# A change to a kernel

A Trainium2 kernel in raw Bass. Each change is traced through the code before it is run; then its result is given, and at the end why.

## The inputs

From the reference program:

~~~python
D_MODEL = 1024
BATCH = 1
SEQ = 256
DEPTH = 2
DEC_BATCH = 8
DEC_SEQ = 8
PAST_LEN = 1024
PAGE_SIZE = 128
HEAD_DIM = 64
N_MIX_HEADS = D_MODEL // HEAD_DIM
POOL_GROUPS = 4
POOL_WINDOWS = (2, 4, 8, 16)
POOL_GRP = HEAD_DIM
POOL_DIM = POOL_GROUPS * POOL_GRP
POOL_PAST = max(POOL_WINDOWS) - 1
ATT_HEADS = (N_MIX_HEADS - POOL_GROUPS) // 2
ATT_DIM = ATT_HEADS * HEAD_DIM
RET_HEADS = N_MIX_HEADS - POOL_GROUPS - ATT_HEADS
RET_DIM = RET_HEADS * HEAD_DIM
MIX_DIM = POOL_DIM + ATT_DIM + RET_DIM
IN_COLS = POOL_DIM + 3 * ATT_DIM + 4 * RET_DIM
MOBA_BLOCK = 256
MOBA_TOPK = 3
Q_BLOCK = 128
RET_CHUNK = 128
D_FF = ((8 * D_MODEL // 3 + 127) // 128) * 128
EPS = 1e-6
kernel_name = "hybrid_pool_moba_retention_step"
_drawn_inputs = setup_inputs
def setup_inputs(seed: int = 0) -> dict:
    key = jax.random.key(seed)
    ks = jax.random.split(key, 20)
    f32 = jnp.float32
    n_pages = PAST_LEN // PAGE_SIZE
    n_pool = (DEC_BATCH * n_pages * 5 + 3) // 4
    def nrm(k, shape, s):
        return jax.random.normal(k, shape, f32) * s
    page_table = jax.random.permutation(ks[6], n_pool)[:DEC_BATCH * n_pages].reshape(DEC_BATCH, n_pages).astype(jnp.int32)
    return {
        "x_prompt": nrm(ks[0], (BATCH, SEQ, D_MODEL), 1.0),
        "x_sample": nrm(ks[1], (DEC_BATCH, DEC_SEQ, D_MODEL), 1.0),
        "cache_k": nrm(ks[2], (DEPTH, n_pool, PAGE_SIZE, ATT_HEADS, HEAD_DIM), 1.0),
        "cache_v": nrm(ks[3], (DEPTH, n_pool, PAGE_SIZE, ATT_HEADS, HEAD_DIM), 1.0),
        "state_pool": nrm(ks[4], (DEPTH, DEC_BATCH, POOL_PAST, POOL_DIM), 1.0),
        "state_ret": nrm(ks[5], (DEPTH, DEC_BATCH, RET_HEADS, HEAD_DIM, HEAD_DIM), 0.1),
        "page_table": page_table,
        "norm_ffn1": 1.0 + nrm(ks[7], (DEPTH, D_MODEL), 0.02),
        "ffn1_w_in": nrm(ks[8], (DEPTH, D_MODEL, 2 * D_FF), D_MODEL ** -0.5),
        "ffn1_w_out": nrm(ks[9], (DEPTH, D_FF, D_MODEL), D_FF ** -0.5),
        "norm_mix": 1.0 + nrm(ks[10], (DEPTH, D_MODEL), 0.02),
        "w_in": nrm(ks[11], (DEPTH, D_MODEL, IN_COLS), D_MODEL ** -0.5),
        "pool_w": nrm(ks[12], (DEPTH, POOL_GROUPS, POOL_GRP, POOL_GRP), POOL_GRP ** -0.5),
        "pool_scale": 1.0 + nrm(ks[13], (DEPTH, POOL_DIM), 0.1),
        "w_out": nrm(ks[14], (DEPTH, MIX_DIM, D_MODEL), MIX_DIM ** -0.5),
        "norm_ffn2": 1.0 + nrm(ks[15], (DEPTH, D_MODEL), 0.02),
        "ffn2_w_in": nrm(ks[16], (DEPTH, D_MODEL, 2 * D_FF), D_MODEL ** -0.5),
        "ffn2_w_out": nrm(ks[17], (DEPTH, D_FF, D_MODEL), D_FF ** -0.5),
        "norm_final": 1.0 + nrm(ks[18], (D_MODEL,), 0.02),
    }
def setup_inputs(seed=0):
    import zlib
    import numpy as np
    out = dict(_drawn_inputs(seed))
    spreads = {}
    factors = {'norm_ffn1': 3.554, 'norm_final': 8.431, 'pool_scale': 4.111, 'norm_ffn2': 8.0}
    for name, (base, spread) in spreads.items():
        noise = np.random.default_rng([zlib.crc32(name.encode()), seed]).standard_normal(out[name].shape)
        drawn = base * np.exp(spread * noise) if base else spread * noise
        out[name] = __import__('jax').numpy.asarray(drawn.astype(out[name].dtype))
    for name, factor in factors.items():
        out[name] = (out[name] * factor).astype(out[name].dtype)
    return out
~~~

## The kernel

This version passes the check below. Parts that the changes do not touch are left out, as marked.

~~~python
from contextlib import ExitStack
import numpy as np
import concourse.bass as bass
from concourse import mybir
F32 = mybir.dt.float32
F32R = mybir.dt.float32r
I32 = mybir.dt.int32
ALU = mybir.AluOpType
ACT = mybir.ActivationFunctionType
AX = mybir.AxisListType.X
P = 128
D = 1024
KT = D // P
DEPTH = 2
SEQ = 256
NB, NT = 8, 8
SMP = NB * NT
TOK = SEQ + SMP
HD = 64
H = 6
HDIM = H * HD
POOL = 256
WINDOWS = (2, 4, 8, 16)
PAST = 15
PAGE = 128
PAGES = 8
PAST_LEN = PAGE * PAGES
POOL_PAGES = 80
FF = 2816
FT = FF // P
ZT = 23
EPS = 1e-6
BIG = 1.0e30
ATT_SCALE = HD ** -0.5
SLOPES = [2.0 ** (-8.0 * (h + 1) / H) for h in range(H)]
GAMMAS = [1.0 - 2.0 ** (-5.0 - h) for h in range(H)]
NORMS = 3 * DEPTH + 1
ZU, ZQA, ZKA, ZVA, ZQR, ZKR, ZVR, ZG = 0, 2, 5, 8, 11, 14, 17, 20
OUT_K = ((0, 8), (8, 15), (15, 22))
C_F1I, C_F1O, C_MIX, C_WO, C_F2I, C_F2O, C_ALL = 0, 22, 34, 46, 50, 72, 84
G_F1I, G_F1O, G_MIX, G_WO, G_F2I, G_F2O, G_ALL = 0, 22, 26, 38, 42, 64, 68
GROUPS0 = 4
def constants():
# ... lines 44 to 57 left out
    row_q = np.tile(np.arange(NT), 2 * H)
    row_h = np.tile(np.repeat(np.arange(H), NT), 2)
# ... lines 60 to 82 left out
    c["rank"] = np.tile(np.arange(1, 5, dtype=f), (2 * H * NT, 1))
# ... lines 84 to 88 left out
def build(nc, A, C, O):
    ctx = ExitStack()
    def sb(name, shape, dt=F32):
        return ctx.enter_context(nc.sbuf_tensor(name, shape, dt))
    def sem(name):
        return ctx.enter_context(nc.semaphore(name))
    with ctx:
        x = sb("x", [P, KT, TOK])
        h_hi = sb("h_hi", [P, KT, TOK], F32R)
# ... lines 98 to 101 left out
        rstd = sb("rstd", [P, TOK])
        ssq = sb("ssq", [P, 2, TOK])
        gains = sb("gains", [P, NORMS * KT + 4])
        cst = {n: sb(n, list(C[n].shape)) for n in C}
        ident, head_mean = cst["ident"], cst["head_mean"]
        ones = sb("ones", [P, P])
        eps = sb("eps", [P, 1])
        pages = sb("pages", [1, NB * PAGES], I32)
        wbd = sb("wbd", [P, 2, P])
        q_hi = sb("q_hi", [P, 480], F32R)
        q_lo = sb("q_lo", [P, 480], F32R)
        st = sb("st", [P, 32])
        ss = sb("ss", [96, 48])
        tmp = sb("tmp", [P, 2460])
        t_gate = tmp[:, 0:640].rearrange("p (a n) -> p a n", a=2)
        t_up = tmp[:, 640:1280].rearrange("p (a n) -> p a n", a=2)
# ... lines 118 to 124 left out
        def at(name, shape, dt, base, kb):
            return nc.alloc_sbuf_tensor_at(name, shape, dt, offset=base + int(kb * 1024))
# ... lines 127 to 158 left out
        x_tok = at("x_tok", [P, 3, D], F32, arena_at, 0)
        g_rows = at("g_rows", [NORMS * KT + 4, P], F32, arena_at, 14)
        y_fin = at("y_fin", [P, KT, TOK], F32, arena_at, 0)
        y_tok = at("y_tok", [P, 3, D], F32, arena_at, 14)
        ps = ctx.enter_context(nc.psum_tensor("ps", [P, 8, 512], F32))
# ... lines 164 to 167 left out
        evac_done = sem("evac_done")
# ... lines 169 to 173 left out
        gx_ready = sem("gx_ready")
        sq_done = sem("sq_done")
        ssq_done = sem("ssq_done")
        stat_done = sem("stat_done")
        std_done = sem("std_done")
        loaded = sem("loaded")
        x_loaded = sem("x_loaded")
        prep = sem("prep")
        x_tr = sem("x_tr")
        gain_tr = sem("gain_tr")
        gain_ok = sem("gain_ok")
# ... lines 185 to 204 left out
        pt2_done, pt2_evac, pv_done, ys_hi = sem("pt2_done"), sem("pt2_evac"), sem("pv_done"), sem("ys_hi")
        o_evac, ot_done = sem("o_evac"), sem("ot_done")
        stored_kv, stored_st = sem("stored_kv"), sem("stored_st")
        y_fin_ok, y_tr, y_tok_ok, stored_y = sem("y_fin_ok"), sem("y_tr"), sem("y_tok_ok"), sem("stored_y")
        waited = sem("waited")
        KV_STORES, ST_STORES, AUX_LOADS = 7, 8, 11
        def y_smp(buf, half, p):
            return buf[HD * half:HD * half + HD, 2:5, bass.ds(p * 16 + SEQ, 16)].rearrange("p f (b q) -> p b f q", b=2)
        def o_smp(half):
            return ps[HD * half:HD * half + HD, 7, 0:384].rearrange("p (b f x) -> p b f x", b=2, f=3)[:, :, :, 8 * half:8 * half + 8]
        def wait_apart(engine, semaphore, value):
            engine.wait_ge(semaphore, value)
            engine.sem_inc(waited, 1)
# ... lines 218 to 220 left out
        def _(sp_e):
            def load(src, slot, half, tiles, nk):
                sp_e.wait_ge(split_done, half * 2 + (slot + 1))
                dst = w_raw[:, slot, 0:tiles * P].rearrange("p (k c) -> p k c", k=nk)
                sp_e.dma_start(dst, src).then_inc(w_landed[slot], 16)
            def ffn_in(w, L, c0):
                with sp_e.Fori(0, FT // 2) as i:
                    for slot in range(2):
                        cols = bass.ds(i * 256 + slot * FF, 256)
                        load(w[bass.ds(L, 1), :, cols].rearrange("a (k p) c -> p (a k) c", p=P),
                             slot, L * (C_ALL // 2) + i + c0 // 2, 16, 8)
            def ffn_out(w, L, c0):
                with sp_e.Fori(0, 2) as i:
                    for g in range(2):
                        for n, (a, b) in enumerate(OUT_K):
                            c = 3 * g + n
                            src = w[bass.ds(L, 1), a * P:b * P, bass.ds(i * 512 + 256 * g, 256)]
                            load(src.rearrange("a (k p) c -> p (a k) c", p=P), c % 2,
                                 L * (C_ALL // 2) + i * 3 + (c0 + c) // 2, 2 * (b - a), b - a)
            def square(w, L, c0, at_c, slot, cols=256):
                src = w[bass.ds(L, 1), :, at_c].rearrange("a (k p) c -> p (a k) c", p=P)
                load(src, slot, c0, 8 * cols // P, 8)
            sp_e.dma_start(x_tok[:, 0:2, :], A["x_prompt"][0].rearrange("(t p) d -> p t d", p=P)).then_inc(x_loaded, 16)
            sp_e.dma_start(x_tok[0:SMP, 2, :], A["x_sample"].rearrange("b t d -> (b t) d")).then_inc(x_loaded, 16)
            sp_e.dma_start(ident[:], C["ident"]).then_inc(x_loaded, 16)
            for n, name in enumerate(("norm_ffn1", "norm_mix", "norm_ffn2")):
                for l in range(DEPTH):
                    r0 = (3 * l + n) * KT
                    sp_e.dma_start(g_rows[r0:r0 + KT, :], A[name][l].rearrange("(k p) -> k p", p=P)).then_inc(x_loaded, 16)
            sp_e.dma_start(g_rows[NORMS * KT - KT:NORMS * KT, :],
                           A["norm_final"].rearrange("(k p) -> k p", p=P)).then_inc(x_loaded, 16)
            sp_e.dma_start(g_rows[NORMS * KT:NORMS * KT + 4, :],
                           A["pool_scale"].rearrange("l (k p) -> (l k) p", p=P)).then_inc(x_loaded, 16)
            with sp_e.Fori(0, DEPTH) as L:
                half0 = L * (C_ALL // 2)
                ffn_in(A["ffn1_w_in"], L, C_F1I)
                ffn_out(A["ffn1_w_out"], L, C_F1O)
                with sp_e.Fori(0, 5) as i:
                    for slot in range(2):
# ... lines 260 to 303 left out
                    square(A["w_out"], L, half0 + (C_WO // 2 + 1), slice(512 + 256 * slot, 768 + 256 * slot), slot)
                ffn_in(A["ffn2_w_in"], L, C_F2I)
                ffn_out(A["ffn2_w_out"], L, C_F2O)
            sp_e.wait_ge(y_tok_ok, 3)
            sp_e.dma_start(O["y_prompt"][0].rearrange("(t p) d -> p t d", p=P), y_tok[:, 0:2, :]).then_inc(stored_y, 16)
            sp_e.dma_start(O["y_sample"].rearrange("b t d -> (b t) d"), y_tok[0:SMP, 2, :]).then_inc(stored_y, 16)
            sp_e.wait_ge(stored_y, 32)
            sp_e.wait_ge(stored_kv, 16 * KV_STORES * DEPTH)
            sp_e.wait_ge(stored_st, 16 * ST_STORES * DEPTH)
        @block.gpsimd
        def _(pool):
            pool.dma_start(pages[:], A["page_table"].rearrange("b n -> (b n)").unsqueeze(0)).then_inc(loaded, 16)
            for n in C:
                if n != "ident":
                    pool.dma_start(cst[n][:], C[n]).then_inc(loaded, 16)
            pool.memset(wbd[:], 0.0).then_inc(prep, 1)
            pool.memset(q_hi[:].bitcast(F32), 0.0).then_inc(prep, 1)
            pool.memset(q_lo[:].bitcast(F32), 0.0).then_inc(prep, 1)
            def add_squares(q):
                for j in range(4):
                    s = sq_slot[j % 2]
                    if j == 0:
                        wait_apart(pool, sq_done, q + (j + 1))
                        pool.tensor_copy(ssq[:], s).then_inc(ssq_done, 1)
                    else:
                        pool.drain()
                        pool.wait_ge(sq_done, q + (j + 1))
                        pool.tensor_tensor(ssq[:], ssq[:], s, ALU.add).then_inc(ssq_done, 1)
            def load_k(L, g, slot, first=False):
                if not first:
                    wait_apart(pool, kt_tr, L * 48 + g * 3 - 3)
                for j in range(4):
                    page = pool.value_load(pages[0:1, bass.ds(g * 4 + j, 1)], min_val=0, max_val=POOL_PAGES - 1)
                    pool.dma_start(kbuf[:, slot, j, :],
                                   A["cache_k"][L, page].rearrange("t h d -> t (h d)")).then_inc(k_landed[slot], 16)
            add_squares(0)
            with pool.Fori(0, DEPTH) as L:
                add_squares(L * 12 + 4)
                pool.wait_ge(chunk_used, L * C_ALL + (C_MIX + 2))
                for t in range(2):
                    for a in range(2):
# ... lines 345 to 350 left out
                pool.dma_start(pre_tok[:], A["state_pool"][L].rearrange("b t c -> (b t) c")).then_inc(aux_loaded, 16)
                wait_apart(pool, chunk_used, L * C_ALL + (C_MIX + 7))
                load_k(L, 0, 0, True)
                load_k(L, 1, 1, True)
# ... lines 355 to 397 left out
        def _(act):
            def hi_split(half, slot):
                act.wait_ge(w_landed[slot], half * 16 + 16)
                act.wait_ge(chunk_used, half * 2 + (slot + 1))
                act.activation(w_hi[:, slot, :], w_raw[:, slot, :], ACT.Copy).then_inc(hi_done, 1)
            def ffn_in(L, c0, g0, f):
                with act.Fori(0, FT // 2) as i:
                    half = L * (C_ALL // 2) + i + (c0 // 2 + 1)
                    n = f * (FT // 2) + i + 1
                    hi_split(half, 0)
                    act.wait_ge(evac_done, L * G_ALL + i * 2 + (GROUPS0 + g0 + 1))
                    act.activation(t_sil, t_gate, ACT.Silu).then_inc(silu_ready, 1)
                    hi_split(half, 1)
                    act.wait_ge(a_ready, n)
                    act.activation(act_hi[:, bass.ds(i * 2, 2), :], t_up, ACT.Copy).then_inc(a_hi, 1)
            def gx_pair(dst, norm, o, groups):
                act.wait_ge(evac_done, groups)
                for k in (2 * o, 2 * o + 1):
                    ins = act.activation(dst[:, k, :], x[:, k, :], ACT.Copy, scale=gains[:, bass.ds(norm * KT + k, 1)])
                ins.then_inc(g_hi_done, 1)
            def squares(norm, o):
                if o >= 2:
                    act.wait_ge(ssq_done, norm * 4 + (o - 1))
                act.activation(sq_slot[o % 2], x[:, 2 * o:2 * o + 2, :], ACT.Square).then_inc(sq_done, 1)
            def root(n):
                act.wait_ge(stat_done, n)
                act.activation(rstd[:], ps[:, 4, 0:TOK], ACT.Sqrt, scale=1.0 / D, bias=eps[:, 0:1]).then_inc(std_done, 1)
            def ffn_out(L, c0, g0, norm, dst, ahead):
                for g in range(4):
                    for n in range(3):
                        if n == 2:
                            gx_pair(dst, norm, g, L * G_ALL + (GROUPS0 + g0 + g + 1))
                            squares(norm, g)
                        c = 3 * g + n + 2
                        if ahead or c < 12:
                            hi_split(L * (C_ALL // 2) + (c0 + c) // 2, c % 2)
            act.wait_ge(gain_ok, 1)
            for j in range(4):
                gx_pair(h_hi, 0, j, j + 1)
                squares(0, j)
            with act.Fori(0, DEPTH) as L:
                half0 = L * (C_ALL // 2)
                norm = L * 3
                hi_split(half0, 0)
                hi_split(half0, 1)
                root(norm + 1)
                ffn_in(L, C_F1I, G_F1I, L * 2)
                ffn_out(L, C_F1O, G_F1O, norm + 1, h_hi, True)
                root(norm + 2)
                with act.Fori(0, 5) as i:
                    for slot in range(2):
                        hi_split(half0 + i + (C_MIX // 2 + 1), slot)
                hi_split(half0 + C_WO // 2, 0)
                def tokens(t):
                    n = P if t < 2 else SMP
                    for kind, bank, dst in ((0, 4, ka_tok[0:n, t, :]),
                                            (1, 5, va_tok[:, t, :] if t < 2 else v_own[:, :]),
                                            (3, 7, vr_tok[0:n, t, :])):
                        act.wait_ge(tr_done, 12 * L + (4 * t + kind + 1))
                        act.activation(dst, ps[0:n, bank, 0:HDIM], ACT.Copy).then_inc(tr_act, 1)
# ... lines 458 to 466 left out
                def exp(h):
                    s = h % 2
                    act.wait_ge(s_max, H * L + (h + 1))
                    act.activation(s_p[:, s, 0:256], s_p[:, s, 0:256], ACT.Exp, scale=ATT_SCALE, bias=st[:, 0 + 2 * s:1 + 2 * s],
                                   accum_out=st[:, 4 + 2 * s:5 + 2 * s])
                    act.activation(s_p[:, s, 256:384], s_p[:, s, 256:384], ACT.Exp, scale=ATT_SCALE, bias=st[:, 1 + 2 * s:2 + 2 * s],
                                   accum_out=st[:, 5 + 2 * s:6 + 2 * s]).then_inc(s_exp, 1)
                def att_hi(f):
                    act.wait_ge(oa_done, 3 * L + (f + 1))
                    act.activation(h_hi[:, 2 + f, 0:SEQ], ps[:, 4, 0:SEQ], ACT.Copy).then_inc(oa_hi, 1)
# ... lines 477 to 499 left out
                def or_high(f):
                    act.wait_ge(or_ready, 3 * L + (f + 1))
                    act.activation(h_hi[:, 5 + f, :], z[:, ZG + f, :], ACT.Copy).then_inc(or_hi, 1)
                def qprep(p):
                    for half in range(2):
                        for bb in range(2):
                            ins = act.activation(
                                q_hi[HD * half:HD * half + HD, :].rearrange("p (f c) -> p f c", f=3)[:, :, 8 * half + 96 * bb:8 * half + 96 * bb + 8],
                                q_smp[HD * half:HD * half + HD, :, bass.ds(p * 16 + 8 * bb, 8)], ACT.Copy)
                    ins.then_inc(qp_hi, 1)
                def kt_evac(p, i):
                    act.wait_ge(sc_done, L * 16 + p * 4 + (i + 1))
                    for f in range(3):
                        act.wait_ge(kt_tr, L * 48 + p * 12 + (3 * i + f + 1))
                        act.activation(kt_hi[:, i % 2, f, :], ps[:, 4 + f, :], ACT.Copy).then_inc(kt_hi_s, 1)
                def exps(p):
                    act.wait_ge(sm_bias, L * 4 + p + 1)
                    for n in range(5):
                        a, b = (256 * n, 256 * n + 256) if n < 4 else (PAST_LEN, PAST_LEN + SMP)
                        ins = act.activation(sp[:, a:b], sp[:, a:b], ACT.Exp, bias=ss[:, 32 + n:33 + n],
                                             accum_out=ss[:, 40 + n:41 + n])
                    ins.then_inc(sm_exp, 1)
                def probs_evac(p):
                    act.wait_ge(pt2_done, L * 8 + p * 2 + 2)
                    act.activation(pt_s[:, 0:5, :], ps[:, 3, 0:480].rearrange("p (n c) -> p n c", c=96), ACT.Copy).then_inc(pt2_evac, 1)
                    act.wait_ge(pt2_done, L * 8 + p * 2 + 3)
                    act.activation(pt_s[:, 5:8, :], ps[:, 2, 0:288].rearrange("p (n c) -> p n c", c=96), ACT.Copy)
                    act.activation(pt_s[0:SMP, 8, :], ps[0:SMP, 2, 288:384], ACT.Copy).then_inc(pt2_evac, 1)
                def out_evac(p, bb):
                    act.wait_ge(pv_done, L * NB + p * 2 + (bb + 1))
                    act.activation(o_tok[:, bb, :], ps[0:48, (7, 3)[bb], 0:HDIM], ACT.Copy).then_inc(o_evac, 1)
                def y_high(p):
                    act.wait_ge(ot_done, L * 4 + p + 1)
                    for half in range(2):
                        ins = act.activation(y_smp(h_hi, half, p), o_smp(half), ACT.Copy)
                    ins.then_inc(ys_hi, 1)
# ... lines 536 to 571 left out
                    hi_split(half0 + (C_WO // 2 + 1 + g // 2), g % 2)
                root(norm + 3)
                ffn_in(L, C_F2I, G_F2I, L * 2 + 1)
                ffn_out(L, C_F2O, G_F2O, norm + 3, h_hi, False)
            root(NORMS)
            for t in range(3):
                n = P if t < 2 else SMP
                for j in range(2):
                    act.wait_ge(y_tr, 2 * t + j + 1)
                    ins = act.activation(y_tok[0:n, t, 512 * j:512 * j + 512], ps[0:n, 2 * t + j, :], ACT.Copy)
                ins.then_inc(y_tok_ok, 1)
        @block.vector
        def _(dve):
            def lo_split(half, slot):
                dve.wait_ge(hi_done, half * 2 + (slot + 1))
                dve.tensor_tensor(w_lo[:, slot, :], w_raw[:, slot, :], w_hi[:, slot, :].bitcast(F32),
                                  ALU.subtract).then_inc(split_done, 1)
            def gx_pair(hi, lo, norm, o):
                dve.wait_ge(g_hi_done, norm * 4 + (o + 1))
                for k in (2 * o, 2 * o + 1):
                    ins = dve.scalar_tensor_tensor(out=lo[:, k, :], in0=x[:, k, :], scalar=gains[:, bass.ds(norm * KT + k, 1)],
                                                   in1=hi[:, k, :].bitcast(F32), op0=ALU.mult, op1=ALU.subtract)
                ins.then_inc(gx_ready, 1)
            def invert(n):
                dve.wait_ge(std_done, n)
                dve.reciprocal(rstd[:], rstd[:])
                dve.drain()
            def ffn_in(L, c0, g0, f):
                with dve.Fori(0, FT // 2) as i:
                    half = L * (C_ALL // 2) + i + (c0 // 2 + 1)
                    n = f * (FT // 2) + i + 1
                    dve.wait_ge(chunk_used, L * C_ALL + i * 2 + (c0 + 3))
                    dve.tensor_tensor(t_gate, ps[:, 0:2, 0:TOK], bc2(rstd[:]), ALU.mult).then_inc(evac_done, 1)
                    lo_split(half, 0)
                    dve.drain()
                    dve.wait_ge(chunk_used, L * C_ALL + i * 2 + (c0 + 4))
                    dve.tensor_tensor(t_up, ps[:, 2:4, 0:TOK], bc2(rstd[:]), ALU.mult).then_inc(evac_done, 1)
                    dve.drain()
                    dve.wait_ge(silu_ready, n)
                    dve.tensor_tensor(t_up, t_up, t_sil, ALU.mult).then_inc(a_ready, 1)
                    lo_split(half, 1)
                    dve.wait_ge(a_hi, n)
                    dve.tensor_tensor(act_lo[:, bass.ds(i * 2, 2), :], t_up, act_hi[:, bass.ds(i * 2, 2), :].bitcast(F32),
                                      ALU.subtract).then_inc(act_ready, 1)
            def add_to_x(L, g, chunks, scale):
                dve.wait_ge(chunk_used, L * C_ALL + (chunks + 2))
                b = 2 * (g % 2)
                dve.scalar_tensor_tensor(out=x[:, 2 * g:2 * g + 2, :], in0=ps[:, b:b + 2, 0:TOK], scalar=scale,
                                         in1=x[:, 2 * g:2 * g + 2, :], op0=ALU.mult, op1=ALU.add).then_inc(evac_done, 1)
                dve.drain()
            def ffn_out(L, c0, norm, ahead):
                for g in range(4):
                    for n in range(3):
                        if n == 2:
                            add_to_x(L, g, c0 + 3 * g + 3, 0.5)
                            gx_pair(h_hi, h_lo, norm, g)
                        c = 3 * g + n + 2
                        if ahead or c < 12:
                            lo_split(L * (C_ALL // 2) + (c0 + c) // 2, c % 2)
            dve.memset(ones[:], 1.0).then_inc(prep, 1)
            dve.memset(eps[:], EPS).then_inc(prep, 1)
            dve.memset(ss[:], 0.0).then_inc(prep, 1)
            dve.sem_inc(split_done, 2)
            dve.sem_inc(kt_ok, 3)
            dve.wait_ge(gain_tr, 1)
            dve.tensor_copy(gains[:], ps[:, 4, 0:NORMS * KT + 4]).then_inc(gain_ok, 1)
            dve.drain()
            for j in range(4):
                dve.wait_ge(x_tr, j + 1)
                b = 2 * (j % 2)
                dve.tensor_copy(x[:, 2 * j:2 * j + 2, :], ps[:, b:b + 2, 0:TOK]).then_inc(evac_done, 1)
                dve.drain()
                gx_pair(h_hi, h_lo, 0, j)
            dve.wait_ge(loaded, 16 * len(C))
            with dve.Fori(0, DEPTH) as L:
                half0 = L * (C_ALL // 2)
                norm = L * 3
                lo_split(half0, 0)
                lo_split(half0, 1)
                invert(norm + 1)
                ffn_in(L, C_F1I, G_F1I, L * 2)
                ffn_out(L, C_F1O, norm + 1, True)
                invert(norm + 2)
                with dve.Fori(0, 5) as i:
                    for slot in range(2):
                        dve.wait_ge(chunk_used, L * C_ALL + i * 2 + (C_MIX + slot + 3))
                        dve.tensor_tensor(z[:, bass.ds(i * 4 + 2 * slot, 2), :], ps[:, 2 * slot:2 * slot + 2, 0:TOK],
                                          bc2(rstd[:]), ALU.mult).then_inc(evac_done, 1)
                        lo_split(half0 + i + (C_MIX // 2 + 1), slot)
                def k_tokens(t):
                    n = P if t < 2 else SMP
                    dve.wait_ge(tr_done, 12 * L + (4 * t + 3))
                    dve.tensor_tensor(kr_tok[0:n, t, :].rearrange("p (h d) -> p h d", h=H),
                                      ps[0:n, 6, 0:HDIM].rearrange("p (h d) -> p h d", h=H),
                                      cst["k_decay"][0:n, t, :].unsqueeze(2).to_broadcast([n, H, HD]), ALU.mult).then_inc(tr_dve, 1)
                dve.wait_ge(chunk_used, L * C_ALL + (C_MIX + 13))
                dve.tensor_tensor(z[:, 20:22, :], ps[:, 0:2, 0:TOK], bc2(rstd[:]), ALU.mult).then_inc(evac_done, 1)
                lo_split(half0 + (C_WO // 2), 0)
                k_tokens(0)
                dve.wait_ge(chunk_used, L * C_ALL + (C_MIX + 14))
                dve.tensor_tensor(z[:, 22, :], ps[:, 2, 0:TOK], rstd[:], ALU.mult).then_inc(evac_done, 1)
                dve.drain()
                es = ext[:, 542:910].rearrange("p (t b n) -> p t b n", t=2, b=NB)
# ... lines 675 to 696 left out
                def decay_mask(h):
                    dve.wait_ge(r_done, H * L + (h + 1))
                    p, s = att_p[h % 2], att_s[h % 2]
                    dve.tensor_tensor(p[:, 0:256], ps[:, 5, 0:256], cst["decay_p"][:, h, :], ALU.mult)
                    dve.tensor_tensor(p[:, 256:384], ps[:, 5, 256:384], cst["decay_p"][:, h, 0:P], ALU.mult)
                    dve.tensor_tensor(s[:], ps[0:SMP, 5, 384:448], cst["decay_s"][:, h, :], ALU.mult).then_inc(r_mask, 1)
                def normalise(h):
                    s = h % 2
                    dve.wait_ge(s_exp, H * L + (h + 1))
                    dve.reciprocal(st[:, 12:14], st[:, 4 + 2 * s:6 + 2 * s])
                    dve.drain()
                    dve.tensor_scalar(s_p[:, s, 0:256], s_p[:, s, 0:256], st[:, 12:13], None, ALU.mult)
                    dve.tensor_scalar(s_p[:, s, 256:384], s_p[:, s, 256:384], st[:, 13:14], None, ALU.mult).then_inc(p_norm, 1)
                def gate(f):
                    dve.wait_ge(or_done, 3 * L + (f + 1))
                    dve.tensor_tensor(z[:, ZG + f, :], ps[:, 7, 0:TOK], z[:, ZG + f, :], ALU.mult).then_inc(o_gated, 1)
                def att_lo(f):
                    dve.wait_ge(oa_hi, 3 * L + (f + 1))
                    dve.tensor_tensor(h_lo[:, 2 + f, 0:SEQ], ps[:, 4, 0:SEQ], h_hi[:, 2 + f, 0:SEQ].bitcast(F32),
                                      ALU.subtract).then_inc(y_ready, 1)
                def new_state(f):
                    dve.wait_ge(vbd_used, H * L + (2 * f + 2))
                    dve.scalar_tensor_tensor(out=s0[:, f, :, :].rearrange("p b v -> p (b v)"),
                                             in0=s0[:, f, :, :].rearrange("p b v -> p (b v)"), scalar=cst["c_decay"][:, f:f + 1],
                                             in1=ps[:, 6, :], op0=ALU.mult, op1=ALU.add).then_inc(st_smp, 1)
# ... lines 722 to 746 left out
                def or_norm(f):
                    dve.wait_ge(o_std, 3 * L + (f + 1))
                    dve.reciprocal(o_sq[:, f, :], o_sq[:, f, :])
                    dve.drain()
                    dve.tensor_tensor(z[:, ZG + f, :], z[:, ZG + f, :], o_sq[:, f, :], ALU.mult).then_inc(or_ready, 1)
                def or_lo(f):
                    dve.wait_ge(or_hi, 3 * L + (f + 1))
                    dve.tensor_tensor(h_lo[:, 5 + f, :], z[:, ZG + f, :], h_hi[:, 5 + f, :].bitcast(F32),
                                      ALU.subtract).then_inc(y_ready, 1)
# ... lines 756 to 766 left out
                def kt_rest(p, i):
                    for f in range(3):
                        dve.wait_ge(kt_hi_s, L * 48 + p * 12 + (3 * i + f + 1))
                        dve.tensor_tensor(kt_lo[:, i % 2, f, :], ps[:, 4 + f, :], kt_hi[:, i % 2, f, :].bitcast(F32),
                                          ALU.subtract).then_inc(kt_ok, 1)
                def soft_in(p):
                    R = slice(0, 96)
# ... lines 774 to 801 left out
                def soft_b(p):
                    dve.wait_ge(sm_exp, L * 4 + p + 1)
                    dve.tensor_reduce(ss[:, 45:46], ss[:, 40:45], AX, ALU.add)
                    dve.drain()
                    dve.reciprocal(ss[:, 46:47], ss[:, 45:46])
                    dve.drain()
                    dve.tensor_scalar(sp[:], sp[:], ss[:, 46:47], None, ALU.mult).then_inc(sm_ok, 1)
                def y_rest(p):
                    dve.wait_ge(ys_hi, L * 4 + p + 1)
                    for half in range(2):
                        ins = dve.tensor_tensor(y_smp(h_lo, half, p), o_smp(half), y_smp(h_hi, half, p).bitcast(F32), ALU.subtract)
                    ins.then_inc(y_ready, 1)
# ... lines 814 to 845 left out
                    lo_split(half0 + (C_WO // 2 + 1 + g // 2), g % 2)
                invert(norm + 3)
                ffn_in(L, C_F2I, G_F2I, L * 2 + 1)
                ffn_out(L, C_F2O, norm + 3, False)
            invert(NORMS)
            for k in range(KT):
                c = (NORMS - 1) * KT + k
                ins = dve.scalar_tensor_tensor(out=y_fin[:, k, :], in0=x[:, k, :], scalar=gains[:, c:c + 1], in1=rstd[:],
                                               op0=ALU.mult, op1=ALU.mult)
            ins.then_inc(y_fin_ok, 1)
        @block.tensor
        def _(pe):
            def products(slot, nk, cols, k0, k_all, hi, lo, bank, ready=None):
                for a in range(cols):
                    for kk in range(nk):
                        k = k0 + kk
                        if a == 0 and ready and kk in ready:
                            pe.wait_ge(*ready[kk])
                        w = slice((kk * cols + a) * P, (kk * cols + a + 1) * P)
                        out = ps[:, bank + a, 0:TOK]
                        pe.matmul(out, w_hi[:, slot, w], hi[:, k, :], start=(k == 0), stop=False)
                        pe.matmul(out, w_hi[:, slot, w], lo[:, k, :], start=False, stop=False)
                        ins = pe.matmul(out, w_lo[:, slot, w], hi[:, k, :], start=False, stop=(k == k_all - 1))
                ins.then_inc(chunk_used, 1)
            def chunk_split(half, slot):
                pe.wait_ge(split_done, half * 2 + (slot + 3))
            def banks_free(L, g):
                pe.wait_ge(evac_done, L * G_ALL + (GROUPS0 - 1) + g)
            def sum_squares(n):
                pe.wait_ge(ssq_done, n * 4)
                pe.matmul(ps[:, 4, 0:TOK], ones[:], ssq[:, 0, :], start=True, stop=False)
                pe.matmul(ps[:, 4, 0:TOK], ones[:], ssq[:, 1, :], start=False, stop=True).then_inc(stat_done, 1)
            def square_group(L, half, g, slot, hi, lo, ready, cols=2):
                chunk_split(half, slot)
                banks_free(L, g)
                products(slot, KT, cols, 0, KT, hi, lo, 2 * slot, ready)
            def gx(norm):
                return {0: (gx_ready, norm * 4 + 3), 6: (gx_ready, norm * 4 + 4)}
            def ffn_in(L, c0, g0, norm, hi, lo):
                half = L * (C_ALL // 2) + c0 // 2
                square_group(L, half, g0, 0, hi, lo, gx(norm))
                sum_squares(norm + 1)
                square_group(L, half, g0 + 1, 1, hi, lo, None)
                with pe.Fori(1, FT // 2) as i:
                    for slot in range(2):
                        square_group(L, half + i, i * 2 + (g0 + slot), slot, hi, lo, None)
            def ffn_out(L, c0, g0, f):
                with pe.Fori(0, 2) as i:
                    for g in range(2):
                        for n, (a, b) in enumerate(OUT_K):
                            c = 3 * g + n
                            chunk_split(L * (C_ALL // 2) + i * 3 + (c0 + c) // 2, c % 2)
                            pe.wait_ge(act_ready, f * (FT // 2) + (b + 1) // 2)
                            if n == 0:
                                banks_free(L, i * 2 + (g0 + g))
                            products(c % 2, b - a, 2, a, FT, act_hi, act_lo, 2 * g)
            for s, n in ((chunk_used, 2), (sc_done, 2), (pt2_done, 1)):
                pe.sem_inc(s, n)
            pe.wait_ge(x_loaded, 16 * 11)
            pe.transpose(ps[:, 4, 0:NORMS * KT + 4], g_rows[:], ident[0:NORMS * KT + 4, 0:NORMS * KT + 4]).then_inc(gain_tr, 1)
            for j in range(4):
                if j >= 2:
                    pe.wait_ge(evac_done, j - 1)
                for a in range(2):
                    k = 2 * j + a
# ... lines 911 to 951 left out
                def scores(h):
                    f, o, s = h // 2, HD * (h % 2), h % 2
                    if h >= 2:
                        wait_apart(pe, s_max, H * L + (h - 1))
                    q, k = z[o:o + HD, ZQA + f, :], z[o:o + HD, ZKA + f, :]
                    pe.matmul(ps[:, s, 0:256], q[:, P:2 * P], k[:, 0:SEQ], start=True, stop=True)
                    pe.matmul(ps[:, s, 256:384], q[:, 0:P], k[:, 0:P], start=True, stop=True).then_inc(s_done, 1)
# ... lines 959 to 1147 left out
                    square_group(L, half0 + (C_WO // 2 + 1), G_WO + 2 + slot, slot, h_hi, h_lo, None)
                ffn_in(L, C_F2I, G_F2I, norm + 2, g_hi, g_lo)
                ffn_out(L, C_F2O, G_F2O, L * 2 + 1)
            sum_squares(NORMS)
            pe.wait_ge(y_fin_ok, 1)
            for t in range(3):
                n = P if t < 2 else SMP
                for j in range(2):
                    for k in range(4):
                        ins = pe.transpose(ps[0:n, 2 * t + j, P * k:P * k + P], y_fin[:, 4 * j + k, t * P:t * P + n], ident[:])
                    ins.then_inc(y_tr, 1)
_INS = ["x_prompt", "x_sample", "cache_k", "cache_v", "state_pool", "state_ret", "page_table", "norm_ffn1", "ffn1_w_in",
        "ffn1_w_out", "norm_mix", "w_in", "pool_w", "pool_scale", "w_out", "norm_ffn2", "ffn2_w_in", "ffn2_w_out",
        "norm_final"]
_OUTS = [("y_prompt", (1, SEQ, D)), ("y_sample", (NB, NT, D)),
# ... lines 1163 to 1166 left out
def kernel(**inputs):
# ... lines 1168 to 1170 left out
    arrays, A, C, O = {}, {}, {}, {}
    for name in _INS:
        a = np.ascontiguousarray(inputs[name])
        arrays["in_" + name] = a
        A[name] = nc.dram_tensor("in_" + name, a.shape, mybir.dt.from_np(a.dtype), kind="ExternalInput").ap()
    for name, a in constants().items():
        arrays["c_" + name] = a
        C[name] = nc.dram_tensor("c_" + name, a.shape, F32, kind="ExternalInput").ap()
    for name, shape in _OUTS:
        O[name] = nc.dram_tensor("out_" + name, shape, F32, kind="ExternalOutput").ap()
# ... lines 1181 to 1184 left out
~~~

## The check

Each version is built for the chip and then run in the instruction-level simulator with its race detector on. The run must end, and the outputs must be finite and agree with the reference within bounds. A version can fail by a data race, a semaphore race, a deadlock, NaN or inf, wrong values, a read of memory that it has not written, or a refusal by the build. The simulator fills memory that was never written with NaN and refuses most reads of bytes that still belong to an earlier tile.

## Change 1, to the kernel above

~~~diff
--- before.py
+++ after.py
@@ -111,6 +111,7 @@
         q_hi = sb("q_hi", [P, 480], F32R)
         q_lo = sb("q_lo", [P, 480], F32R)
         st = sb("st", [P, 32])
+        rstd_tok = sb("rstd_tok", [P, 4])
         ss = sb("ss", [96, 48])
         tmp = sb("tmp", [P, 2460])
         t_gate = tmp[:, 0:640].rearrange("p (a n) -> p a n", a=2)
@@ -177,7 +178,8 @@
         stat_done = sem("stat_done")
         std_done = sem("std_done")
         loaded = sem("loaded")
-        x_loaded = sem("x_loaded")
+        x_loaded, gain_loaded = sem("x_loaded"), sem("gain_loaded")
+        GAIN_LOADS = 3 * DEPTH + 2
         prep = sem("prep")
         x_tr = sem("x_tr")
         gain_tr = sem("gain_tr")
@@ -205,7 +207,8 @@
         pt2_done, pt2_evac, pv_done, ys_hi = sem("pt2_done"), sem("pt2_evac"), sem("pv_done"), sem("ys_hi")
         o_evac, ot_done = sem("o_evac"), sem("ot_done")
         stored_kv, stored_st = sem("stored_kv"), sem("stored_st")
-        y_fin_ok, y_tr, y_tok_ok, stored_y = sem("y_fin_ok"), sem("y_tr"), sem("y_tok_ok"), sem("stored_y")
+        y_fin_act, y_fin_dve, y_tr = sem("y_fin_act"), sem("y_fin_dve"), sem("y_tr")
+        y_tok_act, y_tok_dve, rstd_ok, stored_y = sem("y_tok_act"), sem("y_tok_dve"), sem("rstd_ok"), sem("stored_y")
         waited = sem("waited")
         KV_STORES, ST_STORES, AUX_LOADS = 7, 8, 11
         def y_smp(buf, half, p):
@@ -223,8 +226,12 @@
                 sp_e.wait_ge(split_done, half * 2 + (slot + 1))
                 dst = w_raw[:, slot, 0:tiles * P].rearrange("p (k c) -> p k c", k=nk)
                 sp_e.dma_start(dst, src).then_inc(w_landed[slot], 16)
-            def ffn_in(w, L, c0):
-                with sp_e.Fori(0, FT // 2) as i:
+            def ffn_in_first(w, layer, half):
+                for slot in range(2):
+                    cols = slice(slot * FF, slot * FF + 256)
+                    load(w[layer:layer + 1, :, cols].rearrange("a (k p) c -> p (a k) c", p=P), slot, half, 16, 8)
+            def ffn_in(w, L, c0, start=0):
+                with sp_e.Fori(start, FT // 2) as i:
                     for slot in range(2):
                         cols = bass.ds(i * 256 + slot * FF, 256)
                         load(w[bass.ds(L, 1), :, cols].rearrange("a (k p) c -> p (a k) c", p=P),
@@ -240,20 +247,14 @@
             def square(w, L, c0, at_c, slot, cols=256):
                 src = w[bass.ds(L, 1), :, at_c].rearrange("a (k p) c -> p (a k) c", p=P)
                 load(src, slot, c0, 8 * cols // P, 8)
-            sp_e.dma_start(x_tok[:, 0:2, :], A["x_prompt"][0].rearrange("(t p) d -> p t d", p=P)).then_inc(x_loaded, 16)
+            sp_e.dma_start(ident[:], C["ident"]).then_inc(x_loaded, 16)
+            for t in range(2):
+                sp_e.dma_start(x_tok[:, t, :], A["x_prompt"][0, t * P:t * P + P, :]).then_inc(x_loaded, 16)
             sp_e.dma_start(x_tok[0:SMP, 2, :], A["x_sample"].rearrange("b t d -> (b t) d")).then_inc(x_loaded, 16)
-            sp_e.dma_start(ident[:], C["ident"]).then_inc(x_loaded, 16)
-            for n, name in enumerate(("norm_ffn1", "norm_mix", "norm_ffn2")):
-                for l in range(DEPTH):
-                    r0 = (3 * l + n) * KT
-                    sp_e.dma_start(g_rows[r0:r0 + KT, :], A[name][l].rearrange("(k p) -> k p", p=P)).then_inc(x_loaded, 16)
-            sp_e.dma_start(g_rows[NORMS * KT - KT:NORMS * KT, :],
-                           A["norm_final"].rearrange("(k p) -> k p", p=P)).then_inc(x_loaded, 16)
-            sp_e.dma_start(g_rows[NORMS * KT:NORMS * KT + 4, :],
-                           A["pool_scale"].rearrange("l (k p) -> (l k) p", p=P)).then_inc(x_loaded, 16)
+            ffn_in_first(A["ffn1_w_in"], 0, 0)
             with sp_e.Fori(0, DEPTH) as L:
                 half0 = L * (C_ALL // 2)
-                ffn_in(A["ffn1_w_in"], L, C_F1I)
+                ffn_in(A["ffn1_w_in"], L, C_F1I, 1)
                 ffn_out(A["ffn1_w_out"], L, C_F1O)
                 with sp_e.Fori(0, 5) as i:
                     for slot in range(2):
@@ -304,18 +305,20 @@
                     square(A["w_out"], L, half0 + (C_WO // 2 + 1), slice(512 + 256 * slot, 768 + 256 * slot), slot)
                 ffn_in(A["ffn2_w_in"], L, C_F2I)
                 ffn_out(A["ffn2_w_out"], L, C_F2O)
-            sp_e.wait_ge(y_tok_ok, 3)
-            sp_e.dma_start(O["y_prompt"][0].rearrange("(t p) d -> p t d", p=P), y_tok[:, 0:2, :]).then_inc(stored_y, 16)
+                ffn_in_first(A["ffn1_w_in"], DEPTH - 1, half0 + C_ALL // 2)
+            for t in range(2):
+                sp_e.wait_ge(y_tok_act, t + 1)
+                sp_e.wait_ge(y_tok_dve, t + 1)
+                sp_e.dma_start(O["y_prompt"][0, t * P:t * P + P, :], y_tok[:, t, :]).then_inc(stored_y, 16)
+            sp_e.wait_ge(y_tok_act, 3)
+            sp_e.wait_ge(y_tok_dve, 3)
             sp_e.dma_start(O["y_sample"].rearrange("b t d -> (b t) d"), y_tok[0:SMP, 2, :]).then_inc(stored_y, 16)
-            sp_e.wait_ge(stored_y, 32)
+            sp_e.wait_ge(stored_y, 48)
             sp_e.wait_ge(stored_kv, 16 * KV_STORES * DEPTH)
             sp_e.wait_ge(stored_st, 16 * ST_STORES * DEPTH)
         @block.gpsimd
         def _(pool):
             pool.dma_start(pages[:], A["page_table"].rearrange("b n -> (b n)").unsqueeze(0)).then_inc(loaded, 16)
-            for n in C:
-                if n != "ident":
-                    pool.dma_start(cst[n][:], C[n]).then_inc(loaded, 16)
             pool.memset(wbd[:], 0.0).then_inc(prep, 1)
             pool.memset(q_hi[:].bitcast(F32), 0.0).then_inc(prep, 1)
             pool.memset(q_lo[:].bitcast(F32), 0.0).then_inc(prep, 1)
@@ -337,6 +340,9 @@
                     pool.dma_start(kbuf[:, slot, j, :],
                                    A["cache_k"][L, page].rearrange("t h d -> t (h d)")).then_inc(k_landed[slot], 16)
             add_squares(0)
+            for n in C:
+                if n != "ident":
+                    pool.dma_start(cst[n][:], C[n]).then_inc(loaded, 16)
             with pool.Fori(0, DEPTH) as L:
                 add_squares(L * 12 + 4)
                 pool.wait_ge(chunk_used, L * C_ALL + (C_MIX + 2))
@@ -422,27 +428,34 @@
             def root(n):
                 act.wait_ge(stat_done, n)
                 act.activation(rstd[:], ps[:, 4, 0:TOK], ACT.Sqrt, scale=1.0 / D, bias=eps[:, 0:1]).then_inc(std_done, 1)
-            def ffn_out(L, c0, g0, norm, dst, ahead):
+            def ffn_out(L, c0, g0, norm, dst):
                 for g in range(4):
                     for n in range(3):
                         if n == 2:
                             gx_pair(dst, norm, g, L * G_ALL + (GROUPS0 + g0 + g + 1))
                             squares(norm, g)
                         c = 3 * g + n + 2
-                        if ahead or c < 12:
-                            hi_split(L * (C_ALL // 2) + (c0 + c) // 2, c % 2)
+                        hi_split(L * (C_ALL // 2) + (c0 + c) // 2, c % 2)
+            for layer in range(DEPTH):
+                for n, name in enumerate(("norm_ffn1", "norm_mix", "norm_ffn2")):
+                    r0 = (3 * layer + n) * KT
+                    act.dma_start(g_rows[r0:r0 + KT, :], A[name][layer].rearrange("(k p) -> k p", p=P)).then_inc(gain_loaded, 16)
+            act.dma_start(g_rows[NORMS * KT - KT:NORMS * KT, :],
+                          A["norm_final"].rearrange("(k p) -> k p", p=P)).then_inc(gain_loaded, 16)
+            act.dma_start(g_rows[NORMS * KT:NORMS * KT + 4, :],
+                          A["pool_scale"].rearrange("l (k p) -> (l k) p", p=P)).then_inc(gain_loaded, 16)
             act.wait_ge(gain_ok, 1)
             for j in range(4):
                 gx_pair(h_hi, 0, j, j + 1)
                 squares(0, j)
+                if j % 2:
+                    hi_split(0, j // 2)
             with act.Fori(0, DEPTH) as L:
                 half0 = L * (C_ALL // 2)
                 norm = L * 3
-                hi_split(half0, 0)
-                hi_split(half0, 1)
                 root(norm + 1)
                 ffn_in(L, C_F1I, G_F1I, L * 2)
-                ffn_out(L, C_F1O, G_F1O, norm + 1, h_hi, True)
+                ffn_out(L, C_F1O, G_F1O, norm + 1, h_hi)
                 root(norm + 2)
                 with act.Fori(0, 5) as i:
                     for slot in range(2):
@@ -572,14 +585,19 @@
                     hi_split(half0 + (C_WO // 2 + 1 + g // 2), g % 2)
                 root(norm + 3)
                 ffn_in(L, C_F2I, G_F2I, L * 2 + 1)
-                ffn_out(L, C_F2O, G_F2O, norm + 3, h_hi, False)
-            root(NORMS)
+                ffn_out(L, C_F2O, G_F2O, norm + 3, h_hi)
+            act.wait_ge(evac_done, GROUPS0 + DEPTH * G_ALL)
+            for k in range(KT // 2):
+                c = (NORMS - 1) * KT + k
+                ins = act.activation(y_fin[:, k, :], x[:, k, :], ACT.Copy, scale=gains[:, c:c + 1])
+            ins.then_inc(y_fin_act, 1)
+            act.wait_ge(stat_done, NORMS)
+            act.activation(rstd_tok[:, 0:2], ps[:, 6, 0:2], ACT.Sqrt, scale=1.0 / D, bias=eps[:, 0:1])
+            act.activation(rstd_tok[0:SMP, 2:3], ps[0:SMP, 6, 2:3], ACT.Sqrt, scale=1.0 / D, bias=eps[0:SMP, 0:1]).then_inc(std_done, 1)
+            act.wait_ge(rstd_ok, 1)
             for t in range(3):
                 n = P if t < 2 else SMP
-                for j in range(2):
-                    act.wait_ge(y_tr, 2 * t + j + 1)
-                    ins = act.activation(y_tok[0:n, t, 512 * j:512 * j + 512], ps[0:n, 2 * t + j, :], ACT.Copy)
-                ins.then_inc(y_tok_ok, 1)
+                act.activation(y_tok[0:n, t, 0:512], ps[0:n, 2 * t, :], ACT.Copy, scale=rstd_tok[0:n, t:t + 1]).then_inc(y_tok_act, 1)
         @block.vector
         def _(dve):
             def lo_split(half, slot):
@@ -619,38 +637,36 @@
                 dve.scalar_tensor_tensor(out=x[:, 2 * g:2 * g + 2, :], in0=ps[:, b:b + 2, 0:TOK], scalar=scale,
                                          in1=x[:, 2 * g:2 * g + 2, :], op0=ALU.mult, op1=ALU.add).then_inc(evac_done, 1)
                 dve.drain()
-            def ffn_out(L, c0, norm, ahead):
+            def ffn_out(L, c0, norm):
                 for g in range(4):
                     for n in range(3):
                         if n == 2:
                             add_to_x(L, g, c0 + 3 * g + 3, 0.5)
                             gx_pair(h_hi, h_lo, norm, g)
                         c = 3 * g + n + 2
-                        if ahead or c < 12:
-                            lo_split(L * (C_ALL // 2) + (c0 + c) // 2, c % 2)
+                        lo_split(L * (C_ALL // 2) + (c0 + c) // 2, c % 2)
             dve.memset(ones[:], 1.0).then_inc(prep, 1)
             dve.memset(eps[:], EPS).then_inc(prep, 1)
             dve.memset(ss[:], 0.0).then_inc(prep, 1)
             dve.sem_inc(split_done, 2)
             dve.sem_inc(kt_ok, 3)
-            dve.wait_ge(gain_tr, 1)
-            dve.tensor_copy(gains[:], ps[:, 4, 0:NORMS * KT + 4]).then_inc(gain_ok, 1)
-            dve.drain()
             for j in range(4):
+                if j == 0:
+                    dve.wait_ge(gain_tr, 1)
+                    dve.tensor_copy(gains[:], ps[:, 4, 0:NORMS * KT + 4]).then_inc(gain_ok, 1)
                 dve.wait_ge(x_tr, j + 1)
                 b = 2 * (j % 2)
                 dve.tensor_copy(x[:, 2 * j:2 * j + 2, :], ps[:, b:b + 2, 0:TOK]).then_inc(evac_done, 1)
                 dve.drain()
                 gx_pair(h_hi, h_lo, 0, j)
-            dve.wait_ge(loaded, 16 * len(C))
+                if j % 2:
+                    lo_split(0, j // 2)
             with dve.Fori(0, DEPTH) as L:
                 half0 = L * (C_ALL // 2)
                 norm = L * 3
-                lo_split(half0, 0)
-                lo_split(half0, 1)
                 invert(norm + 1)
                 ffn_in(L, C_F1I, G_F1I, L * 2)
-                ffn_out(L, C_F1O, norm + 1, True)
+                ffn_out(L, C_F1O, norm + 1)
                 invert(norm + 2)
                 with dve.Fori(0, 5) as i:
                     for slot in range(2):
@@ -658,6 +674,7 @@
                         dve.tensor_tensor(z[:, bass.ds(i * 4 + 2 * slot, 2), :], ps[:, 2 * slot:2 * slot + 2, 0:TOK],
                                           bc2(rstd[:]), ALU.mult).then_inc(evac_done, 1)
                         lo_split(half0 + i + (C_MIX // 2 + 1), slot)
+                dve.wait_ge(loaded, 16 * len(C))
                 def k_tokens(t):
                     n = P if t < 2 else SMP
                     dve.wait_ge(tr_done, 12 * L + (4 * t + 3))
@@ -846,13 +863,19 @@
                     lo_split(half0 + (C_WO // 2 + 1 + g // 2), g % 2)
                 invert(norm + 3)
                 ffn_in(L, C_F2I, G_F2I, L * 2 + 1)
-                ffn_out(L, C_F2O, norm + 3, False)
-            invert(NORMS)
-            for k in range(KT):
+                ffn_out(L, C_F2O, norm + 3)
+            for k in range(KT // 2, KT):
                 c = (NORMS - 1) * KT + k
-                ins = dve.scalar_tensor_tensor(out=y_fin[:, k, :], in0=x[:, k, :], scalar=gains[:, c:c + 1], in1=rstd[:],
-                                               op0=ALU.mult, op1=ALU.mult)
-            ins.then_inc(y_fin_ok, 1)
+                ins = dve.tensor_scalar(y_fin[:, k, :], x[:, k, :], gains[:, c:c + 1], None, ALU.mult)
+            ins.then_inc(y_fin_dve, 1)
+            dve.wait_ge(std_done, NORMS)
+            dve.reciprocal(rstd_tok[:, 0:2], rstd_tok[:, 0:2])
+            dve.reciprocal(rstd_tok[0:SMP, 2:3], rstd_tok[0:SMP, 2:3]).then_inc(rstd_ok, 1)
+            dve.drain()
+            for t in range(3):
+                n = P if t < 2 else SMP
+                dve.wait_ge(y_tr, t + 1)
+                dve.tensor_scalar(y_tok[0:n, t, 512:D], ps[0:n, 2 * t + 1, :], rstd_tok[0:n, t:t + 1], None, ALU.mult).then_inc(y_tok_dve, 1)
         @block.tensor
         def _(pe):
             def products(slot, nk, cols, k0, k_all, hi, lo, bank, ready=None):
@@ -880,7 +903,7 @@
                 banks_free(L, g)
                 products(slot, KT, cols, 0, KT, hi, lo, 2 * slot, ready)
             def gx(norm):
-                return {0: (gx_ready, norm * 4 + 3), 6: (gx_ready, norm * 4 + 4)}
+                return {2 * o: (gx_ready, norm * 4 + (o + 1)) for o in range(4)}
             def ffn_in(L, c0, g0, norm, hi, lo):
                 half = L * (C_ALL // 2) + c0 // 2
                 square_group(L, half, g0, 0, hi, lo, gx(norm))
@@ -901,9 +924,11 @@
                             products(c % 2, b - a, 2, a, FT, act_hi, act_lo, 2 * g)
             for s, n in ((chunk_used, 2), (sc_done, 2), (pt2_done, 1)):
                 pe.sem_inc(s, n)
-            pe.wait_ge(x_loaded, 16 * 11)
-            pe.transpose(ps[:, 4, 0:NORMS * KT + 4], g_rows[:], ident[0:NORMS * KT + 4, 0:NORMS * KT + 4]).then_inc(gain_tr, 1)
+            pe.wait_ge(x_loaded, 16 * 4)
             for j in range(4):
+                if j == 1:
+                    pe.wait_ge(gain_loaded, 16 * GAIN_LOADS)
+                    pe.transpose(ps[:, 4, 0:NORMS * KT + 4], g_rows[:], ident[0:NORMS * KT + 4, 0:NORMS * KT + 4]).then_inc(gain_tr, 1)
                 if j >= 2:
                     pe.wait_ge(evac_done, j - 1)
                 for a in range(2):
@@ -1148,14 +1173,20 @@
                     square_group(L, half0 + (C_WO // 2 + 1), G_WO + 2 + slot, slot, h_hi, h_lo, None)
                 ffn_in(L, C_F2I, G_F2I, norm + 2, g_hi, g_lo)
                 ffn_out(L, C_F2O, G_F2O, L * 2 + 1)
-            sum_squares(NORMS)
-            pe.wait_ge(y_fin_ok, 1)
+            pe.wait_ge(y_fin_act, 1)
+            pe.wait_ge(y_fin_dve, 1)
             for t in range(3):
                 n = P if t < 2 else SMP
-                for j in range(2):
-                    for k in range(4):
-                        ins = pe.transpose(ps[0:n, 2 * t + j, P * k:P * k + P], y_fin[:, 4 * j + k, t * P:t * P + n], ident[:])
-                    ins.then_inc(y_tr, 1)
+                for k in range(KT):
+                    ins = pe.transpose(ps[0:n, 2 * t + k // 4, P * (k % 4):P * (k % 4) + P], y_fin[:, k, t * P:t * P + n], ident[:])
+                ins.then_inc(y_tr, 1)
+                if t == 0:
+                    pe.wait_ge(ssq_done, NORMS * 4)
+                    for u in range(3):
+                        m = P if u < 2 else SMP
+                        for a in range(2):
+                            ins = pe.matmul(ps[0:m, 6, u:u + 1], ssq[:, a, u * P:u * P + m], ones[:, 0:1], start=(a == 0), stop=(a == 1))
+                    ins.then_inc(stat_done, 1)
 _INS = ["x_prompt", "x_sample", "cache_k", "cache_v", "state_pool", "state_ret", "page_table", "norm_ffn1", "ffn1_w_in",
         "ffn1_w_out", "norm_mix", "w_in", "pool_w", "pool_scale", "w_out", "norm_ffn2", "ffn2_w_in", "ffn2_w_out",
         "norm_final"]
~~~

### Trace

1. The hunks, in the diff's order.
   - New SBUF tile `rstd_tok` [128, 4].
   - New semaphore `gain_loaded` with `GAIN_LOADS` = 8. `y_fin_ok` and `y_tok_ok` are split into `_act`/`_dve` pairs, and `rstd_ok` is added.
   - SP: new `ffn_in_first`; `ffn_in` gets a start; the x loads are reordered and the gain loads leave SP.
   - SP: a first-weights prefetch at each layer's end; the y stores become three.
   - Pool: the constant DMAs move behind `add_squares(0)`; `pages` stays first.
   - ACT: eight gain DMAs; `ffn_out` always splits ahead; `hi_split(0, ...)` moves into the start loop; new tail over `y_fin`, `rstd_tok`, PSUM banks 6, 0, 2, 4 and `y_tok` columns 0:512.
   - DVE: mirrored splits; the gain copy moves to j == 0; the `loaded` wait moves behind the five-trip mix loop; new tail over banks 1, 3, 5.
   - PE: the `gx` table has four entries; the gain transpose moves to j == 1; the tail sums squares into bank 6 after t == 0.

2. Load counts. SP issues ident, two `x_prompt` tiles and `x_sample`: four DMAs, 64, matching `pe.wait_ge(x_loaded, 16 * 4)`. ACT issues 6 + 1 + 1 = 8, matching `16 * GAIN_LOADS` = 128. Both waits ask for the full total, as the Trainium skill's DMA page requires. Counts agree.

3. Start order. PE at j = 0 fills banks 0 and 1, and at j = 1 transposes the gains into bank 4, then fills banks 2 and 3. DVE at j = 0 waits `gain_tr` 1, copies the gains, waits `x_tr` 1, copies x, drains, and enters `gx_pair`. Does the dropped drain leave `gains` stale for DVE's own `scalar_tensor_tensor`? The drain after the x copy stands between them. Does PE wait on DVE before `gain_tr`? Its first `evac_done` wait is at j = 2, for value 1, after the gain transpose. No cycle.

4. The weight pipeline across layers. In the last `ffn_out`, c = 12 and 13 give half (72 + 12) // 2 = 42 and (72 + 13) // 2 = 42, slots 0 and 1.
   - L = 0: SP loads half0 + 42 = 42 of layer 1, waiting `split_done` 85 for slot 0. Initial 2 plus 83 splits (through half 41, slot 0) gives 85.
   - `hi_split(42, 1)` waits `chunk_used` 86 = 2 + 84, all of layer 0. PE needs only splits through half 41 for that.
   - L = 1: the loaded pair at half 84 is a duplicate of layer 1 that no chunk uses. `w_landed[slot]` reaches 85 × 16, which `84 * 16 + 16` asks for. `split_done` 169 = 2 + 167 is reached by half 83, slot 0.

   The `ffn_in` loop starts at 1, so landings stay one per half. First trip: half 0 waits 16, with `chunk_used` 1 and 2 met by PE's initial 2. Balanced, with no deadlock.

5. The early `hi_split(0, 0)` at j = 1 writes `w_hi` while PE may still read `x_tok`. Whether those overlap depends on the allocations, which are left out; this is not decided here.

6. The moved `loaded` wait. Pool's `value_load(pages[...])` in `load_k(L, 0, 0, True)` needs the `pages` DMA landed. The printed Pool lines hold no wait on `loaded`; before the change the order could come through DVE's wait ahead of the layer loop, then `split_done`, PE, and `chunk_used`. At L = 0 Pool now goes on at `chunk_used` = 34 + 7 = 41, that is 39 real chunks, mix chunks 0 to 4. DVE passes those inside the five-trip loop, before its new `dve.wait_ge(loaded, 16 * len(C))`. So that chain no longer covers `pages`. Lines 345 to 350 lie before this read and could hold a wait, and left-out PE lines could too, so this stays a strong suspicion rather than a proof.

7. `y_fin`. ACT waits `evac_done` = 4 + 2 × 68 = 140, the last `add_to_x`, then writes k = 0 to 3. DVE writes k = 4 to 7 after its own drain. PE waits both semaphores. `y_fin` takes 8 × 320 × 4 = 10240 bytes from arena offset 0, below `y_tok` at 14 KiB. Closed by the two waits.

8. The sum of squares in bank 6. For u = 0, 1, 2 with m = 128, 128, 64, the matmul gives [m, 1] from `ssq[:, a, ...]` and `ones[:, 0:1]`. Each u uses `start` at a = 0 and accumulates at a = 1 directly after it. The Trainium skill's PSUM page says a start clears the bank's bits but not its data, so u = 1 leaves column 0 intact. `ssq_done` 28 covers all four pair sums of the seventh norm. `stat_done` reaches 7 with six earlier sums, three per layer. Arithmetic is right: multiplying by 1/rms after the transpose equals multiplying before it.

9. `rstd_tok`. ACT writes columns 0:2 on 128 partitions and column 2 on 64, then raises `std_done` to 7. DVE waits 7, takes the reciprocals, raises `rstd_ok`, and drains before using the values itself. ACT waits `rstd_ok` 1. Every read region was written.

10. The final evacuation. DVE has `dve.wait_ge(y_tr, t + 1)` before reading bank 2t + 1. ACT's loop is only `act.activation(y_tok[0:n, t, 0:512], ps[0:n, 2 * t, :], ...)`; the old `act.wait_ge(y_tr, 2 * t + j + 1)` went with the removed block. Does another wait cover it?
   - t = 0, bank 0: PE's transposes for t = 0 precede the bank 6 matmuls, ACT waited for their `stat_done`, and the tensor engine page gives matmuls completing in program order. Covered.
   - t = 1, bank 2: PE issues those transposes after the matmul that raises `stat_done`. ACT's last wait is `rstd_ok`, which DVE raises before its first `y_tr` wait. DVE's path to it is `std_done`, from ACT, from `stat_done`. Nothing in that chain includes `y_tr` 2.
   - t = 2, bank 4: `y_tr` 3 likewise is in no ACT wait.

   So ACT's reads of banks 2 and 4 and PE's writes to them have no order, on any schedule. PE may well finish first in time, but no semaphore says so; and if the two overlap, they share a bank and its quadrants.

11. Stores. SP waits `y_tok_act` and `y_tok_dve` at t + 1 each, then 3, and 3 × 16 = 48 for `stored_y`. Consistent, and it does not order ACT behind PE.

12. Weighing. The counts, the prefetch and the new arithmetic hold. The missing order between PE's transposes into banks 2 and 4 and ACT's reads is certain from printed lines; the `pages` read at L = 0 may be an earlier instance of the same kind. ACT's reads and PE's writes there are unordered accesses to one memory, so the race detector is expected to report a data race, even where the timing would have given right values.

Verdict before the run: it fails with a data race (chance of passing: 4 in 100).

### Result

The version failed with a data race.

~~~text
PsumBankConflict: PSUM bank conflict (core 0): Activation READ(ps) and the earlier PE WRITE(ps) both use PSUM bank 2, partitions 0-31, and nothing orders them: the earlier instruction is PE instruction #9341 and engine Activation is only synchronized with PE instructions through #9337.
Prior Instruction I-7048 :  PE Matmult out=[dt.float32@ps_set+1408:[[4096, 128], [1, 128]]] in=[dt.float32@ident_set:[[128, 128], [1, 128]], dt.float32@y_fin_85_set+1088:[[2560, 128], [1, 128]]] start_tensor_calc=True stop_tensor_calc=True is_transpose=True tile_size=(128, 128) tile_position=(0, 0) 
Current Instruction I-2974 : ACT Activation out=[dt.float32@y_tok_86_set+1024:[[3072, 128], [1, 512]]] in=[dt.float32@ps_set+1024:[[4096, 128], [1, 512]], 0, dt.float32@rstd_tok_set+1:[[4, 128], [1, 1]], 0] func=ActivationFunctionType.Copy  update:S[y_tok_act]++1
~~~

## Trying a fix

Step 10 found it. PE #9341 is a t == 1 transpose; its output offset 1408 lies in bank 2, columns 384 to 511. ACT's I-2974 reads that bank from 1024 without waiting for `y_tr` 2, while #9337 precedes that transpose. Bank 4 needs `y_tr` 3.

~~~diff
--- before.py
+++ after.py
@@ -598,4 +598,5 @@
             for t in range(3):
                 n = P if t < 2 else SMP
+                act.wait_ge(y_tr, t + 1)
                 act.activation(y_tok[0:n, t, 0:512], ps[0:n, 2 * t, :], ACT.Copy, scale=rstd_tok[0:n, t:t + 1]).then_inc(y_tok_act, 1)
         @block.vector
~~~

PE raises `y_tr` once per token tile, after all eight transposes, so `t + 1` orders ACT's reads of banks 0, 2 and 4, as it already does for DVE. PE waits for nothing from these reads, so no cycle arises. The run got past the suspected `pages` read at layer 0. What remains is a later fault in the stores or the last reads. Chance of passing: 91 in 100.

The patched version passed the check.

The run confirms that waiting for `y_tr` in ACT's loop removes the conflict, and that banks 4 and 5 and the stores raise nothing further; it was not run on a chip. The patch cures the fault and gives up only ACT's unordered reads; at t = 0 the new wait adds no order, since `stat_done` already covered bank 0. The trace's word on `pages` guesses at left-out lines, which the run does not show.

## Why change 1 failed

The deciding rule comes from the Trainium skill's PSUM page: accesses by different engines must be ordered per bank and quadrant. Before the change, `act.wait_ge(y_tr, 2 * t + j + 1)` gave each read that order. Without it the two can overlap: a TensorE write and a ScalarE read at the same time in one bank and quadrant raise `PSUM_COLLISION`, that page says, and the read mostly gets wrong data. ACT could also read before the transposes land. A chip's output could be wrong, depending on timing.

The trace in hindsight. The verdict before the run was right, and step 10 decided it. Bank 4 at t = 2 was not reached by the failing run, but lacked the same wait, and the patched version orders it too. Step 6 stayed a suspicion resting on left-out lines: the patched version keeps the moved `loaded` wait and passed, so the simulator raised nothing over `pages`, without showing which line, if any, orders it and without settling the chip. Step 5, also left to unprinted allocations, is likewise unchanged in the patched version.

To carry over. When a consumer's loop is rewritten and a producer's semaphore is raised partway through the producer's loop, check that each trip's PSUM read still waits, directly or through another engine's semaphore, for an increment that follows that trip's writes. A wait on another reading engine covers this one only if this one then waits, directly or through another engine's semaphore, for something that engine raises after its wait.
